# A change to a kernel

A Trainium2 kernel in Tile. Each change is traced through the code before it is run; then its result is given, and at the end why.

## The inputs

From the reference program:

~~~python
D_MODEL = 1024
BATCH = 1
SEQ = 512
DEPTH = 1
CHUNK = 64
ATT_HEADS = 8
HEAD_DIM = 64
ATT_WIDTH = ATT_HEADS * HEAD_DIM
LRU_WIDTH = D_MODEL - ATT_WIDTH
LRU_BLOCKS = 8
LRU_BLOCK_DIM = LRU_WIDTH // LRU_BLOCKS
CONV_WIDTH = 4
LRU_C = 8.0
Q_BLOCK = 128
N_GROUPS = 4
EXPERTS_PER_GROUP = 8
TOP_K_INNER = 2
D_EXPERT = 256
RMS_EPS = 1e-6
IN_SIZES = (ATT_WIDTH, ATT_WIDTH, ATT_WIDTH, ATT_HEADS, LRU_WIDTH, LRU_WIDTH)
IN_COLS = sum(IN_SIZES)
kernel_name = 'hymba_fox_rglru_hmoe_block'
_drawn_inputs = setup_inputs
def setup_inputs(seed: int = 0) -> dict:
    key = jax.random.key(seed)
    ks = jax.random.split(key, 24)
    nrm = jax.random.normal
    L, D, G, E, F = DEPTH, D_MODEL, N_GROUPS, EXPERTS_PER_GROUP, D_EXPERT
    a0 = jax.random.uniform(ks[10], (L, LRU_WIDTH), minval=0.9, maxval=0.999)
    sig = a0 ** (1.0 / LRU_C)
    lam = jnp.log(sig) - jnp.log1p(-sig)
    return {
        'x': nrm(ks[0], (BATCH, SEQ, D), jnp.float32),
        'mix_norm': 1.0 + 0.05 * nrm(ks[1], (L, D), jnp.float32),
        'w_in': nrm(ks[2], (L, D, IN_COLS), jnp.float32) * D ** -0.5,
        'b_forget': jnp.linspace(1.0, 6.0, ATT_HEADS, dtype=jnp.float32) + 0.1 * nrm(ks[3], (L, ATT_HEADS), jnp.float32),
        'conv_w': nrm(ks[4], (L, CONV_WIDTH, LRU_WIDTH), jnp.float32) * CONV_WIDTH ** -0.5,
        'conv_b': 0.02 * nrm(ks[5], (L, LRU_WIDTH), jnp.float32),
        'w_a': nrm(ks[6], (L, LRU_BLOCKS, LRU_BLOCK_DIM, LRU_BLOCK_DIM), jnp.float32) * LRU_BLOCK_DIM ** -0.5,
        'b_a': 0.02 * nrm(ks[7], (L, LRU_BLOCKS, LRU_BLOCK_DIM), jnp.float32),
        'w_x': nrm(ks[8], (L, LRU_BLOCKS, LRU_BLOCK_DIM, LRU_BLOCK_DIM), jnp.float32) * LRU_BLOCK_DIM ** -0.5,
        'b_x': 0.02 * nrm(ks[9], (L, LRU_BLOCKS, LRU_BLOCK_DIM), jnp.float32),
        'lru_lambda': lam,
        'w_out': nrm(ks[11], (L, D, D), jnp.float32) * D ** -0.5,
        'ffn_norm': 1.0 + 0.05 * nrm(ks[12], (L, D), jnp.float32),
        'w_group': nrm(ks[13], (L, D, G), jnp.float32) * D ** -0.5,
        'b_group': 0.01 * nrm(ks[14], (L, G), jnp.float32),
        'w_inner': nrm(ks[15], (L, G, D, E), jnp.float32) * D ** -0.5,
        'b_inner': 0.01 * nrm(ks[16], (L, G, E), jnp.float32),
        'w_gate': nrm(ks[17], (L, G, E, D, F), jnp.float32) * D ** -0.5,
        'w_up': nrm(ks[18], (L, G, E, D, F), jnp.float32) * D ** -0.5,
        'w_down': nrm(ks[19], (L, G, E, F, D), jnp.float32) * F ** -0.5,
        'final_norm': 1.0 + 0.05 * nrm(ks[20], (D,), jnp.float32),
    }
def setup_inputs(seed=0):
    import zlib
    import numpy as np
    out = dict(_drawn_inputs(seed))
    spreads = {}
    factors = {'b_a': 29.923, 'b_x': 6.488, 'b_group': 3.851, 'b_inner': 3.699}
    for name, (base, spread) in spreads.items():
        noise = np.random.default_rng([zlib.crc32(name.encode()), seed]).standard_normal(out[name].shape)
        drawn = base * np.exp(spread * noise) if base else spread * noise
        out[name] = __import__('jax').numpy.asarray(drawn.astype(out[name].dtype))
    for name, factor in factors.items():
        out[name] = (out[name] * factor).astype(out[name].dtype)
    return out
~~~

## The kernel

This version passes the check below. Parts that the changes do not touch are left out, as marked.

~~~python
from contextlib import ExitStack
import concourse.bass as bass
import concourse.tile as tile
from concourse import mybir
from concourse._compat import with_exitstack
from concourse.masks import make_identity
F32 = mybir.dt.float32
F32R = mybir.dt.float32r
BF16 = mybir.dt.bfloat16
F16 = mybir.dt.float16
I32 = mybir.dt.int32
AF = mybir.ActivationFunctionType
ALU = mybir.AluOpType
AX = mybir.AxisListType
PSUM = bass.MemoryType.PSUM
P = 128
D = 1024
T = 512
NT = T // P
KT = D // P
NH = 8
DH = 64
NG = 4
EG = 8
NE = NG * EG
NS = NE - EG
F = 256
CAP = 32
EPS = 1e-6
H2S = 2.0 ** 16
CS = 2.0 ** 15
C1 = 2.0 ** 11
NRING = 12
SLOT = 2080
NRING_M = 4
NRING_B = 2
# ... lines 37 to 43 stand in the diff
                 w_out, ffn_norm, w_group, b_group, w_inner, b_inner, w_gate, w_up, w_down, final_norm, out):
    nc = tc.nc
    def pool(name, bufs=1, **kw):
        return tc.alloc_tile_pool(name=name, bufs=bufs, reuse_waits="tile", **kw)
    pinned = [0]
    def pin(ins, level=1):
        if pinned[0] >= level:
            tc.keep_in_program_order(ins)
        return ins
    def mm(out_, lhsT, rhs, start, stop):
        pin(nc.tensor.matmul(out=out_, lhsT=lhsT, rhs=rhs, start=start, stop=stop))
    def mm3(out_, lhs, rhs, start, stop):
        (ah, al), (bh, bl) = lhs, rhs
        mm(out_, ah, bh, start, False)
        mm(out_, ah, bl, False, False)
        mm(out_, al, bh, False, stop)
    def tr(out_, in_, n=P):
        pin(nc.tensor.transpose(out=out_, in_=in_, identity=ident[0:n, 0:n]))
    def tt(out_, a, b, op):
        return pin(nc.vector.tensor_tensor(out=out_, in0=a, in1=b, op=op), 2)
    def ts(out_, a, s1, op0, s2=None, op1=ALU.bypass):
        pin(nc.vector.tensor_scalar(out=out_, in0=a, scalar1=s1, scalar2=s2, op0=op0, op1=op1), 2)
    def stt(out_, a, s, b, op0, op1):
        pin(nc.vector.scalar_tensor_tensor(out=out_, in0=a, scalar=s, in1=b, op0=op0, op1=op1), 2)
    def tt_copy(out_, a):
        pin(nc.vector.tensor_copy(out=out_, in_=a), 2)
    def act(out_, in_, func, **kw):
        pin(nc.scalar.activation(out=out_, in_=in_, func=func, **kw), 2)
    def split(hi, lo, src, eng=None):
        act(hi, src, AF.Copy)
        if eng is None:
            return tt(lo, src, hi.bitcast(F32), ALU.subtract)
        return eng.tensor_tensor(out=lo, in0=src, in1=hi.bitcast(F32), op=ALU.subtract)
    def load(out_, in_):
        return tc.keep_in_program_order(nc.sync.dma_start(out=out_, in_=in_))
    def newton(y, t, v):
        tt(t, y, y, ALU.mult)
        stt(t, t, -0.5, v, ALU.mult, ALU.mult)
        stt(y, t, 1.5, y, ALU.add, ALU.mult)
    def rsqrt(ssq, seed_act):
        shape = list(ssq.shape)
        v, y, t = (work.tile(shape, F32, name=f"rs_{i}", tag=f"rs_{i}{shape[1]}", bufs=2) for i in range(3))
        ts(v, ssq, 1.0 / D, ALU.mult, EPS, ALU.add)
        if seed_act:
            act(y, ssq, AF.Sqrt, scale=1.0 / D, bias=eps[:, 0:1])
            nc.vector.reciprocal(out=y, in_=y)
            newton(y, t, v)
        else:
            ts(y.bitcast(I32), v.bitcast(I32), -0.5, ALU.mult, float(0x5F3759DF), ALU.add)
            for _ in range(3):
                newton(y, t, v)
        return y
    def log1p_half(e, tag):
        shape = list(e.shape)
        s, s2, a = (work.tile(shape, F32, name=f"lp_{i}", tag=f"{tag}{i}") for i in range(3))
        ts(s, e, 2.0, ALU.add)
        nc.vector.reciprocal(out=s, in_=s)
# ... lines 101 to 107 left out
    def bc(ap, shape, axis):
        return ap.unsqueeze(axis).broadcast_to(list(shape))
    keep = pool("keep")
    small = pool("small", bufs=2)
    hold = pool("hold", bufs=3)
    work = pool("work")
    ring = pool("ring", bufs=NRING, side="right")
    attn = pool("attn", side="right")
    ps = pool("ps", space=PSUM)
    def psum(tag):
        return ps.tile([P, 512], F32, name="ps_" + tag, tag=tag, bufs={"mm": 2, "tr": 2, "lg": 3, "pv": 1}[tag])
    def slot(dt=F32):
        return ring.tile([P, SLOT], dt, name="slot", tag="slot")
# ... lines 121 to 124 left out
    def w4(name, shape=None, dt=F32):
        return work.tile(shape or [P, D], dt, name=name, tag="w4", bufs=2)
    def w2(name, shape=None, dt=F32):
        return work.tile(shape or [P, T], dt, name=name, tag="w2", bufs=6)
    def hold8():
        return hold.tile([P, 2048], F32R, name="hold8", tag="hold8")
    xs = keep.tile([P, NT, D], F32, name="xs")
# ... lines 132 to 159 left out
    ident = keep.tile([P, P], F32, name="ident")
# ... lines 161 to 167 left out
    def norm_x(t):
# ... lines 169 to 171 left out
        inv = rsqrt(ssq, True)
# ... lines 173 to 176 left out
    def transpose_h(t, h):
        for kk in range(2):
            pt = psum("tr")
# ... lines 180 to 216 left out
    for r0, n, src in ((0, 16, conv_w[0].rearrange("w (c p) -> (w c) p", p=P)),
                       (16, 4, conv_b[0].rearrange("(c p) -> c p", p=P)),
                       (20, 4, b_a[0].rearrange("(c b) j -> c (b j)", b=2)),
                       (24, 4, b_x[0].rearrange("(c b) j -> c (b j)", b=2)),
                       (28, 4, lru_lambda[0].rearrange("(c p) -> c p", p=P))):
# ... lines 222 to 256 left out
    iota1 = keep.tile([P, CAP], F16, name="iota1")
    nc.gpsimd.tensor_copy(out=iota1, in_=iota_f)
    before = work.tile([P, EG, EG], BF16, name="before")
# ... lines 260 to 289 left out
    def run(gen):
        for _ in gen:
            pass
# ... lines 293 to 318 left out
        act(ti_, ti_, AF.Sqrt, scale=0.25)
# ... lines 320 to 331 left out
        act(g2, g2, AF.Tanh, scale=0.7978845608028654)
# ... lines 333 to 348 left out
    pt = psum("tr")
# ... lines 350 to 355 left out
    act(el, el, AF.Exp, scale=-1.0)
# ... lines 357 to 374 left out
    lf = work.tile([P, NT, NH], F32, name="lf", bufs=1)
# ... lines 376 to 379 left out
        act(ef, ef, AF.Exp, scale=-1.0)
# ... lines 381 to 383 left out
    def cumulate():
        pc = psum("lg")
# ... lines 386 to 391 left out
    def cumulate_q():
        pt = psum("tr")
# ... lines 394 to 418 left out
        for kk in range(2):
# ... lines 420 to 461 left out
    def logits(qb, hd):
# ... lines 463 to 474 left out
        nc.vector.reduce_max(out=nb, in_=pl[:, 0:n], axis=AX.X, negate=True)
        ts(nb, nb, c1, ALU.subtract, c1, ALU.add)
        pe = w2("pe")
        act(pe[:, 0:n], pl[:, 0:n], AF.Exp, bias=nb[:, 0:1], accum_out=sm)
        return pe, sm
    def normalize(qb, pe, sm):
        n = (qb + 1) * P
        nc.vector.reciprocal(out=sm, in_=sm)
        ts(pe[:, 0:n], pe[:, 0:n], sm[:, 0:1], ALU.mult)
    def transpose_p(qb, pe):
        n = (qb + 1) * P
        pt = psum("tr")
        for kt in range(qb + 1):
            tr(pt[:, kt * P:(kt + 1) * P], pe[:, kt * P:(kt + 1) * P])
        pT = w2("pT")
        act(pT[:, 0:n], pt[:, 0:n], AF.Copy)
        return pT
    pvs, oTs = {}, {}
    def weigh(qb, hp, pTs):
        if hp == 0:
            pvs[qb] = psum("pv")
        pv = pvs[qb]
        for kt in range(qb + 1):
            for hh in range(2):
                hd = hp * 2 + hh
                mm(pv[hh * DH:(hh + 1) * DH, hp * P:(hp + 1) * P], vv[:, kt, hd * DH:(hd + 1) * DH],
                   pTs[hh][:, kt * P:(kt + 1) * P], kt == 0, kt == qb)
        if hp == 3:
            oT = work.tile([P, 2, 4, P], F32R, name="oT", bufs=1)
            oTs[qb] = [oT[:, i] for i in range(2)]
            split(oTs[qb][0], oTs[qb][1], pv.rearrange("p (c t) -> p c t", t=P))
    def fill_att(qb):
        for n in range(2):
            yield from out_unit(lambda k: [o[:, k, :] for o in oTs[qb]], wa[n], qb, n)
    lg = work.tile([P, NT, NG + NE], F32, name="lg")
    pos1 = keep.tile([P, NT, NG, EG], F16, name="pos1")
    c16 = keep.tile([P, NT, NG, 3, EG], F16, name="c16")
    over = small.tile([P, 2], F32, name="over", bufs=1)
    cnt = [small.tile([P, NS], F32, name=f"cnt{i}", bufs=1) for i in range(2)]
    h2h, h2l, moe = [], [], []
    def fill_router(t):
        ssq = work.tile([P, 1], F32, name="ssq", bufs=2)
        x_kp = xs[:, t, :].rearrange("t (p k) -> t k p", k=KT)
        h2T = w4("h2T", [P, KT, P])
        act(h2T.rearrange("p k t -> p (k t)"), xs[:, t, :], AF.Square, accum_out=ssq)
        for kk in range(2):
            pt = psum("tr")
            for k in range(4):
                tr(pt[:, k * P:(k + 1) * P], x_kp[:, kk * 4 + k, :])
            if kk:
                act(h2T[:, 4:8, :], pt.rearrange("p (k t) -> p k t", t=P), AF.Copy)
            else:
                nc.vector.tensor_copy(out=h2T[:, 0:4, :], in_=pt.rearrange("p (k t) -> p k t", t=P))
        yield
        inv = rsqrt(ssq, False)
        yield
        pr = psum("tr")
        for k in range(KT):
# ... lines 533 to 539 stand in the diff
            h2h.extend([a[:, 0:D], a[:, D:]])
        if t == 0:
            c = hold.tile([P, 4 * D], F16, name="h2l", tag="hold8")
            h2l.extend([c[:, i * D:(i + 1) * D] for i in range(4)])
# ... lines 544 to 561 stand in the diff
        tt(c[:, :, :, 0], c[:, :, :, 0], bc(before[:, 0:n, 0:n], sh, 1), ALU.mult)
        pin(nc.vector.reduce_sum(out=r, in_=c.rearrange("p t e i f -> p t e (i f)"), axis=AX.X), 2)
    def route(hf):
# ... lines 565 to 586 stand in the diff
        mm(pr[:, 0:NE], stri, mf[:, 0, :], True, True)
        mm(pr[:, NE:2 * NE], onesb, mf[:, 0, :], True, False)
        mm(pr[:, NE:2 * NE], stri, mf[:, 1, :], False, True)
        pn = pr[:, 2 * NE:2 * NE + NS]
        mm(pn, onesb, mf[:, 0, EG:], True, False)
        mm(pn, onesb, mf[:, 1, EG:], False, True)
        if hf:
            tt(cnt[1], pn, cnt[0], ALU.add)
        else:
            tt_copy(cnt[0], pn)
        stt(pos1[:, tl], pr[:, 0:2 * NE].rearrange("p (t g e) -> p t g e", t=2, g=NG), 1.0, msk, ALU.add, ALU.mult)
# ... lines 598 to 621 stand in the diff
        stt(o1, o1, C1, cp[:, :, 1], ALU.mult, ALU.subtract)
        ts(cp[:, :, 2], o1, C1, ALU.mult)
        sh = [P, 2, NG, 3 * EG]
        tt(c16[:, tl].rearrange("p t g i e -> p t g (i e)"), bc(go, sh, 3),
           bc(cp.rearrange("p t i e -> p t (i e)"), sh, 2), ALU.mult)
        yield
    flex, urgent = [fill_gate(), fill_lru()], []
    def fill(units, n):
        while n and units:
            try:
                next(units[0])
                n -= 1
            except StopIteration:
                units.pop(0)
    def after(qb):
        yield from fill_att(qb)
        while lru_parts[0] < 8 + 2 * (qb + 1):
            fill(flex, 1)
        yield from fill_router(qb)
        if qb % 2:
            yield from route(qb // 2)
    items = [(qb, hd) for qb in range(NT) for hd in range(NH)]
    st = {}
    pairs = [(qb, hp) for qb in range(NT) for hp in range(4)]
    stage_q(*pairs[0])
    for i in range(len(items) + 3):
        if i >= PIN_FROM:
            pinned[0] = 1
# ... lines 650 to 655 left out
        if 0 <= i - 2 < len(items):
            st[i - 2].append(transpose_p(items[i - 2][0], st[i - 2][0]))
        if 0 <= i - 3 < len(items):
# ... lines 659 to 661 left out
            if hd == NH - 1 and qb < NT - 1:
                urgent.append(after(qb))
# ... lines 664 to 668 left out
    moe.append(pool("moe", bufs=2, side="right"))
    ident16 = moe[0].tile([P, P], F16, name="ident16", bufs=1)
    nc.gpsimd.tensor_copy(out=ident16, in_=ident)
    slotid = []
    bdm = moe[0].tile([P, 3, 4], F32, name="bdm", bufs=1)
    for i in range(3):
        nc.gpsimd.memset(bdm[:, i], 0.5 / CS / C1 ** i)
    affine(bdm, ALU.is_ge, 0.0, 0, [[0, 3], [-CAP, 4]], 1)
    affine(bdm, ALU.is_ge, 0.0, CAP - 1, [[0, 3], [CAP, 4]], -1)
# ... lines 678 to 680 left out
    slotid.append(moe[0].tile([P, NS // 4], F32, name="slotid", bufs=1))
# ... lines 682 to 685 left out
    ring_b = []
    def pst(tag):
        return psum({"gu": "mm", "gz": "lg", "y": "tr", "tr": "pv"}[tag])
    n_chunk = [0]
    first_load = []
    def chunk():
        i = n_chunk[0] % (NRING + NRING_M + NRING_B)
        n_chunk[0] += 1
        if i >= NRING + NRING_M:
            return ring_b[0].tile([P, 2048], F32, name="slot_b", tag="slot_b", bufs=NRING_B)
        if 8 <= i < 8 + NRING_M:
            return moe[0].tile([P, 2048], F32, name="slot_m", tag="slot_m", bufs=NRING_M)
# ... lines 698 to 700 left out
    def first_rank(g):
        return 0 if g == LIGHT else g * EG
# ... lines 703 to 705 left out
    def experts(g, q):
        if g == 0:
            return [slice(q * 4 + e, q * 4 + e + 1) for e in range(4)]
        r0 = first_rank(g) + q * 4
        lds, vals = nc.values_load_multi_w_load_instructions(
            ids[0][0:1, r0:r0 + 4], engines=[mybir.EngineType.SP], min_val=EG, max_val=NE - 1,
            skip_runtime_bounds_check_because="the ranks of the experts are a permutation, whatever the tokens")
        for ld in lds:
            tc.keep_in_program_order(ld)
        return [bass.ds(v, 1) for v in vals]
    def load_gate_up(ex, kc=2):
        gu = [[None] * 4 for _ in range(KT)]
        ec = 4 // kc
        for k in range(0, KT, kc):
            for e in range(0, 4, ec):
                w = chunk().rearrange("p (e u k f) -> p e u k f", e=ec, u=2, k=kc)
                for e2 in range(ec):
                    for u, src in ((0, wg_v), (1, wu_v)):
                        ld = load(w[:, e2, u], src[ex[e + e2]].rearrange("o p k f -> (o p) k f")[:, k:k + kc])
                        if not first_load:
                            first_load.append(ld)
                            tc.add_manual_dep(ld.ins, last_split[-1].ins.name,
                                              mybir.DependencyInfo(mybir.DependencyClass.NoSync,
                                                                   mybir.DependencyReason.SCHED_ONLY),
                                              reason="the slots go to the output weights first")
                for k2 in range(kc):
                    for e2 in range(ec):
                        gu[k + k2][e + e2] = w[:, e2, :, k2]
        return gu
    def load_down(ex, halves=False):
        dn = [[[], []] for _ in range(2)]
        if halves:
            for n in range(2):
                for j in range(2):
                    w = chunk().rearrange("p (e d) -> p e d", e=4)
                    for e in range(4):
                        load(w[:, e], wd_v[ex[e]].rearrange("o r d -> (o r) d")[j * P:(j + 1) * P, n * 512:(n + 1) * 512])
                        dn[n][j].append(w[:, e])
            return dn
        for j in range(2):
            for e in range(0, 4, 2):
                w = chunk().rearrange("p (e d) -> p e d", e=2)
                for e2 in range(2):
                    load(w[:, e2], wd_v[ex[e + e2]].rearrange("o r d -> (o r) d")[j * P:(j + 1) * P])
                    for n in range(2):
                        dn[n][j].append(w[:, e2, n * 512:(n + 1) * 512])
        return dn
    posp, rank1 = [], []
    def sort_parts():
        def y_tile(i, shape, dt):
            return ring_b[0].tile(shape, dt, name=f"srt{i}", tag=f"y{i}", bufs=2)
        io = iota1[:, 0:NS]
        sq2 = [P, NS, NS]
        key = y_tile(0, [P, NS], F32)
        cmp_ = y_tile(1, sq2, F16)
        stt(key, cnt[1], float(CAP), io, ALU.mult, ALU.add)
        tt(cmp_, bc(key, sq2, 1), bc(key, sq2, 2), ALU.is_le)
        rank1.append(moe[0].tile([P, NS], F32, name="rank1", bufs=1))
        pin(nc.vector.reduce_sum(out=rank1[0], in_=cmp_, axis=AX.X), 2)
        yield
        oh = y_tile(1, sq2, F16)
        tt(oh, bc(rank1[0], sq2, 1), bc(io, sq2, 2), ALU.is_equal)
        ex = y_tile(0, sq2, F16)
        tt(ex[0:1], oh[0:1], bc(io[0:1], [1, NS, NS], 1), ALU.mult)
        ids.append(moe[0].tile([1, NS], I32, name="ids", bufs=1))
        idf = moe[0].tile([1, NS], F32, name="idf", tag="cj", bufs=1)
        pin(nc.vector.reduce_sum(out=idf, in_=ex[0:1], axis=AX.X), 2)
        ts(ids[0], idf, float(EG - 1), ALU.add)
        yield
        light = cnt[0]
        stt(light, rank1[0], float(EG), cnt[0], ALU.is_le, ALU.mult)
        p1 = pos1.rearrange("p t g e -> p t (g e)")[:, :, EG:]
        more = y_tile(0, [P, 2, NS], F16)
        stt(more, p1[:, 2:4], 0.0, bc(light, [P, 2, NS], 1), ALU.is_gt, ALU.mult)
        tt(p1[:, 2:4], p1[:, 2:4], more, ALU.add)
        for hf in range(2):
# ... lines 782 to 794 stand in the diff
        parts = gather_parts(g, hf)
# ... lines 796 to 802 stand in the diff
            s_[h] = moe[0].tile([P, 2, EG, CAP], F32R, name=f"s{h}", bufs=1)
            s16[h] = moe[0].tile([P, 2, EG, CAP], F16, name=f"s16{h}", bufs=1)
            for t in range(2):
                tt(s16[h][:, t], bc(iota1, [P, EG, CAP], 1), bc(place_of(g, 2 * h + t), [P, EG, CAP], 2), ALU.is_equal)
            for t in range(2):
                act(s_[h][:, t], s16[h][:, t], AF.Copy)
        yield s16
        xt = (ring_b if hf else moe)[0].tile([P, KT, EG, CAP], F32, name=f"xg{hf}", bufs=1)
        yield xt
# ... lines 812 to 824 stand in the diff
                tt(dst, src, bc(g8s[:, kk * 2:kk * 2 + 2], [P, 2, 256], 2), ALU.mult)
            yield
    def gate_up(pg, xt, gu, q, ks):
        for k in ks:
            for e in range(4):
                mm(pg[e * CAP:(e + 1) * CAP, :], xt[:, k, q * 4 + e, :],
                   gu[k][e], k == 0, k == KT - 1)
    def places(g, q, hfs, s16):
        n = NS * 3 if g else 12
        pt = pst("gz")
        pc = pst("tr")[:, 0:n] if len(hfs) > 1 else pt[:, 2 * P:2 * P + n]
        sq = [(2 * h + t, s16[h][:, t, q * 4:q * 4 + 4, :].rearrange("p e c -> p (e c)")) for h in hfs for t in range(2)]
        rows = [slice(e * CAP, (e + 1) * CAP) for e in range(4)]
        for i, (t, v) in enumerate(sq):
            for r in rows:
                mm(pt[r, i * P:(i + 1) * P], v[:, r], ident16, True, True)
        for i, (t, v) in enumerate(sq):
            c = c16[:, t, 1:].rearrange("p g i e -> p (g i e)") if g else c16[:, t, 0, :, q * 4:q * 4 + 4]
            for r in rows:
                mm(pc[r], v[:, r], c, i == 0, i == len(sq) - 1)
        sT = {}
        for i, h in enumerate(hfs):
            sT[h] = ring_b[0].tile([P, 2, P], F32R, name=f"sT{h}", bufs=1)
            act(sT[h], pt[:, 2 * i * P:2 * (i + 1) * P].rearrange("p (t s) -> p t s", t=2), AF.Copy)
        cw = moe[0].tile([P, 1], F32, name=f"cw{hfs[0]}")
        if g:
            sh = [P, NG - 1, 3, EG]
            cj = moe[0].tile(sh, F32, name="cj", bufs=1)
            r0 = first_rank(g) + q * 4
            for i in range(3):
                stt(cj[:, :, i], rank1[0].rearrange("p (g e) -> p g e", e=EG), slotid[0][:, r0 // 4:r0 // 4 + 1],
                    pc.rearrange("p (g i e) -> p g i e", i=3, e=EG)[:, :, i], ALU.is_equal, ALU.mult)
            cs = moe[0].tile([P, 3], F32, name="cs", bufs=1)
            nc.vector.reduce_sum(out=cs, in_=cj.rearrange("p g i e -> p i g e"), axis=AX.XY)
            tt(cs, cs, sc3, ALU.mult)
            nc.vector.reduce_sum(out=cw, in_=cs, axis=AX.X)
        else:
            cj = moe[0].tile([P, 3, 4], F32, name="cj", bufs=1)
            tt(cj, pc.rearrange("p (i e) -> p i e", i=3), bdm, ALU.mult)
            nc.vector.reduce_sum(out=cw, in_=cj, axis=AX.XY)
        return sT, cw
    def hidden(pg, cw):
        hg = moe[0].tile([P, F], F32, name="hg", bufs=1)
        act(hg, pg[:, 0:F], AF.Tanh, scale=0.5)
        stt(hg, hg, 1.0, pg[:, 0:F], ALU.add, ALU.mult)
        stt(hg, pg[:, F:2 * F], cw[:, 0:1], hg, ALU.mult, ALU.mult)
        return hg
    def hidden_T(hg, pt=None, c0=0):
        pt = pst("tr") if pt is None else pt
        for j in range(2):
            for e in range(4):
                mm(pt[e * CAP:(e + 1) * CAP, c0 + j * P:c0 + (j + 1) * P],
                   hg[:, j * P + e * CAP:j * P + (e + 1) * CAP], ident, True, True)
        hgT = moe[0].tile([P, 2, P], F32, name="hgT")
        tt_copy(hgT, pt[:, c0:c0 + 2 * P].rearrange("p (j s) -> p j s", j=2))
        return hgT
    def down_mm(py, hgT, dn, n, js=(0, 1)):
        for j in js:
            for e in range(4):
                mm(py[e * CAP:(e + 1) * CAP, :], hgT[:, j, e * CAP:(e + 1) * CAP], dn[n][j][e], j == 0, j == 1)
        return py
    def split_y(py):
        y = [ring_b[0].tile([P, 512], F32R, name=f"y{i}", bufs=2) for i in range(2)]
        split(y[0], y[1], py)
        return y
    def down(hgT, dn, n):
        return split_y(down_mm(pst("y"), hgT, dn, n))
    def scatter_to(pz, y, sT, start=True):
        for t in range(2):
            for i in range(2):
                mm(pz[t], sT[:, t, :], y[i], start and i == 0, i == 1)
    def scatter_mm(y, sT):
        pz = [pst("gz") for _ in range(2)]
        scatter_to(pz, y, sT)
        return pz
    def scatter_add(pz, t, n):
        sl = xs[:, t, n * 512:(n + 1) * 512]
        tt(sl, sl, pz, ALU.add)
    def scatter(y, sT, hf, n):
        pz = scatter_mm(y, sT)
        for t in range(2):
            scatter_add(pz[t], 2 * hf + t, n)
    out_v = out[0].rearrange("(t p) d -> p t d", p=P)
    def square_out(t, n, src):
        sl = slice(n * 512, (n + 1) * 512)
        act(yo[t][:, sl], src, AF.Square, accum_out=sso[t // 2][:, n, t % 2:t % 2 + 1])
        if n == 0:
            nc.gpsimd.tensor_tensor(out=yo[t][:, sl], in0=src, in1=gfin[:, sl], op=ALU.mult)
    def write_out(t, n, i1, src):
        sl = slice(n * 512, (n + 1) * 512)
        if n == 0:
            act(yo[t][:, sl], yo[t][:, sl], AF.Copy, scale=i1[:, t % 2:t % 2 + 1])
        else:
            stt(yo[t][:, sl], src, i1[:, t % 2:t % 2 + 1], gfin[:, sl], ALU.mult, ALU.mult)
        nc.sync.dma_start(out=out_v[:, t, sl], in_=yo[t][:, sl])
    fin = []
    def rsqrt_parts(hf):
        v, y, t = (fin[0][:, 4 + 3 * hf + i] for i in range(3))
        tt(t, sso[hf][:, 0], sso[hf][:, 1], ALU.add)
        act(y, t, AF.Sqrt, scale=1.0 / D, bias=eps[:, 0:1])
        ts(v, t, 1.0 / D, ALU.mult, EPS, ALU.add)
        yield y
        pin(nc.vector.reciprocal(out=y, in_=y), 2)
        yield
        tt(t, y, y, ALU.mult)
        yield
        stt(t, t, -0.5, v, ALU.mult, ALU.mult)
        yield
        stt(y, t, 1.5, y, ALU.add, ALU.mult)
# ... lines 934 to 940 stand in the diff
    r3 = fill_router(3)
    pg0 = pst("gu")
    next(g00)
    next(g00)
    next(r3)
    next(g00)
# ... lines 947 to 972 stand in the diff
        else:
            gu0(int(o[0]), int(o[1]))
    pinned[0] = 1
    held = []
    for i, (g, q) in enumerate(quads[:-1]):
        light = g == LIGHT
        pgs = [pg0, pg1] if i == 0 else [pst("gu") for _ in range(1 if light else 2)]
        def gu_k(hf, ks):
            gate_up(pgs[hf], sx[g, hf][1], gus[i], q, ks)
        def load_next():
            ex = experts(*quads[i + 1])
            gus[i + 1] = load_gate_up(ex, 4)
            dns[i + 1] = load_down(ex, i + 2 == len(quads))
        if light:
            gu_k(0, [0])
            held.pop()()
            gu_k(0, range(1, 5))
            sT, cw = places(g, q, (0, 1), sx[g, 0][0])
            gu_k(0, range(5, KT))
            hgT = hidden_T(hidden(pgs[0], cw))
            load_next()
            y0 = down(hgT, dns[i], 0)
            y1 = down(hgT, dns[i], 1)
            for hf in range(2):
                scatter(y0, sT[hf], hf, 0)
            def rest(y=y1, sT=sT):
                for hf in range(2):
                    scatter(y, sT[hf], hf, 1)
# ... lines 1001 to 1006 stand in the diff
                    gu_k(hf, [k])
                if k == 0:
                    held.pop()()
            gu_k(0, range(4, KT))
        sT0, cw0 = places(g, q, (0,), st_[0])
        hg0 = hidden(pgs[0], cw0)
        gu_k(1, range(4, KT - 1))
        hgT0 = hidden_T(hg0)
        gu_k(1, [KT - 1])
        sT1, cw1 = places(g, q, (1,), st_[1])
# ... lines 1017 to 1022 stand in the diff
        y01 = down(hgT0, dns[i], 1)
        py10 = down_mm(pst("y"), hgT1, dns[i], 0)
        scatter(y00, sT0[0], 0, 0)
        scatter(y01, sT0[0], 0, 1)
        if q == 1 and g + 1 != LIGHT:
            sx[g + 1, 1] = gather(g + 1, 1)
        y10 = split_y(py10)
        y11 = down(hgT1, dns[i], 1)
        def rest(y10=y10, y11=y11, sT=sT1[1]):
            scatter(y10, sT, 1, 0)
            scatter(y11, sT, 1, 1)
# ... lines 1034 to 1043 stand in the diff
        if k == 0:
# ... lines 1045 to 1052 stand in the diff
    fin.append(moe[0].tile([P, 10, 2], F32, name="fin", tag="rank1", bufs=1))
    sso = [fin[0][:, 2 * hf:2 * hf + 2] for hf in range(2)]
    pinned[0] = 2
# ... lines 1056 to 1104 stand in the diff
        pps = pool("pps", bufs=2, space=PSUM)
        h2T = [slot()[:, 0:4 * T].rearrange("p (k t) -> p k t", t=T) for _ in range(2)]
        for t in range(NT):
            hf_ = slot()[:, 0:D].rearrange("p (k d) -> p k d", d=P)
            tt(hf_, kd(h2h[t]).bitcast(F32), kd(h2l[t]), ALU.add)
            for k in range(KT):
                pt = pps.tile([P, 512], F32, name="pt")
                tr(pt[:, 0:P], hf_[:, k, :])
                ts(h2T[k // 4][:, k % 4, t * P:(t + 1) * P], pt[:, 0:P], g8s[:, k:k + 1], ALU.mult)
        wj_v = w_down[0].rearrange("g e (j p) d -> (g e) p j d", p=P)
        ov_v = slot()[:, 0:NT * NE].rearrange("p (t e) -> p t e", e=NE)
        c_v = [c16[:, :, :, i, :].rearrange("p t g e -> p (t g) e") for i in range(3)]
        ov3 = ov_v.rearrange("p t (g e) -> p (t g) e", e=EG)
        ts(ov3, c_v[2], 1.0 / C1, ALU.mult)
        for i in (1, 0):
            tt(ov3, ov3, c_v[i], ALU.add)
            ts(ov3, ov3, 1.0 / (C1 if i else CS), ALU.mult)
        stt(ov3, pos1.rearrange("p t g e -> p (t g) e"), float(CAP), ov3, ALU.is_gt, ALU.mult)
        w = [slot()[:, 0:2048].rearrange("p (k f) -> p k f", f=F) for _ in range(2)]
        wdn = slot()[:, 0:2048].rearrange("p (j d) -> p j d", d=D)
        hT_ = slot()[:, 0:2 * T].rearrange("p (j t) -> p j t", t=T)
        with tc.For_i(0, NE, 1) as e:
            for dst, src in ((w[0], wg_v), (w[1], wu_v), (wdn, wj_v)):
                nc.sync.dma_start(out=dst, in_=src[bass.ds(e, 1)].rearrange("o p a b -> (o p) a b"))
            for j in range(2):
                pp = [pps.tile([P, 512], F32, name=f"pp{i}", bufs=1) for i in range(2)]
                for i in range(2):
                    for k in range(KT):
                        mm(pp[i], w[i][:, k, j * P:(j + 1) * P], h2T[k // 4][:, k % 4, :], k == 0, k == KT - 1)
                act(hT_[:, j, :], pp[0], AF.Tanh, scale=0.5)
                stt(hT_[:, j, :], hT_[:, j, :], 1.0, pp[0], ALU.add, ALU.mult)
                stt(hT_[:, j, :], pp[1], 0.5, hT_[:, j, :], ALU.mult, ALU.mult)
            for t in range(NT):
                for n in range(2):
                    py = pps.tile([P, 512], F32, name="pyd")
                    for j in range(2):
                        mm(py, hT_[:, j, t * P:(t + 1) * P], wdn[:, j, n * 512:(n + 1) * 512], j == 0, j == 1)
                    sl = xs[:, t, n * 512:(n + 1) * 512]
                    stt(sl, py, ov_v[:, t, bass.ds(e, 1)], sl, ALU.mult, ALU.add)
        gfin = slot()[:, 0:D]
        nc.sync.dma_start(out=gfin, in_=final_norm.partition_broadcast(P))
        for hf in range(2):
            for t in range(2 * hf, 2 * hf + 2):
                for n in range(2):
                    square_out(t, n, xs[:, t, n * 512:(n + 1) * 512])
            nn = rsqrt_parts(hf)
            ii = next(nn)
            run(nn)
            for t in range(2 * hf, 2 * hf + 2):
                for n in range(2):
                    write_out(t, n, ii, xs[:, t, n * 512:(n + 1) * 512])
        pps.release()
    ring_b[0].release()
    moe[0].release()
    ring.release()
    for p_ in (hold, small, keep):
# ... lines 1161 to 1163 left out
_OUT = ((1, T, D), 'float32')
def kernel(**inputs):
# ... lines 1166 to 1174 left out
    shape, dtype = _OUT
# ... lines 1176 to 1180 left out
~~~

## The check

Each version is built for the chip and then run in the instruction-level simulator with its race detector on. The run must end, and the outputs must be finite and agree with the reference within bounds. A version can fail by a data race, a semaphore race, a deadlock, NaN or inf, wrong values, a read of memory that it has not written, or a refusal by the build. The simulator fills memory that was never written with NaN and refuses most reads of bytes that still belong to an earlier tile. Tile gives a tile its slot at its first write; tiles of one tag take their slots in the order in which the code first writes them, while other ready work may be reordered; a deadlock over slots is found when the kernel is built.

## Change 1, to the kernel above

~~~diff
--- before.py
+++ after.py
@@ -37,7 +37,7 @@
 FLEX = "22222213311010010100010001034021512"
 URGENT = "00010000000212103031111211002103020"
 PIN_FROM = 28
-FIRST = "00 01 02 03 rank 04 05 weights sort gather sort 06 10 11 gather sort 12 gather sort 07 13 gather sort"
+FIRST = "00 01 02 03 04 05 rank 06 07 gather gather 10 11 sort gather 12 13 weights gather"
 LOG1P = [1.0 / (2 * k + 1) for k in range(1, 8)]
 @with_exitstack
 def block_kernel(ctx, tc, x, mix_norm, w_in, b_forget, conv_w, conv_b, w_a, b_a, w_x, b_x, lru_lambda,
@@ -533,7 +533,7 @@
             mm(pr[:, 0:NG + NE], h2T[:, k, :], wr[:, k, :], k == 0, k == KT - 1)
         stt(lg[:, t, :], pr[:, 0:NG + NE], inv[:, 0:1], br, ALU.mult, ALU.add)
         yield
-        invs = work.tile([P, 1], F32, name="invs", bufs=2)
+        invs = (moe[0] if t == 3 else work).tile([P, 1], F32, name="invs", bufs=1 if t == 3 else 2)
         ts(invs, inv, H2S, ALU.mult)
         if t % 2 == 0:
             a = hold8()
@@ -544,18 +544,13 @@
         hi, lo = kd(h2h[t]), kd(h2l[t])
         act(hi, x_kp, AF.Copy, scale=invs[:, 0:1])
         if t == 3:
-            v = kd(w4("h2s"))
-            act(v, x_kp, AF.Copy, scale=invs[:, 0:1])
-            nc.gpsimd.tensor_tensor(out=lo, in0=v, in1=hi.bitcast(F32), op=ALU.subtract)
-        else:
-            stt(lo, x_kp, invs[:, 0:1], hi.bitcast(F32), ALU.mult, ALU.subtract)
+            yield
+        stt(lo, x_kp, invs[:, 0:1], hi.bitcast(F32), ALU.mult, ALU.subtract)
         yield
     def kd(ap):
         return ap.rearrange("p (k d) -> p k d", d=P)
-    def rt(n, name, tag=None):
-        return work.tile([P, 2, n], F32, name=name, tag=tag or name, bufs=1)
-    def ranks(r, v, n):
-        c = work.tile([P, 2, n, 2, n], BF16, name="cmp", tag="si", bufs=1)
+    def ranks(r, v, n, two_bytes):
+        c = two_bytes([P, 2, n, 2, n], BF16, "cmp")
         sh = [P, 2, n, n]
         for i, op in ((0, ALU.is_equal), (1, ALU.is_gt)):
             tt(c[:, :, :, i], bc(v, sh, 2), bc(v, sh, 3), op)
@@ -565,22 +560,35 @@
         tl = slice(2 * hf, 2 * hf + 2)
         s4d = [P, 2, NG, EG]
         lgg = lg[:, tl, 0:NG]
-        go = rt(NG, "go")
-        il, o1, o2 = (rt(EG, name, f"lf{i}") for i, name in enumerate(("il", "o1", "o2")))
-        mg, m1, m2, gw = (rt(1, name) for name in ("mg", "m1", "m2", "gw"))
-        ranks(go, lgg, NG)
-        yield
-        si = work.tile(s4d, F32, name="si", bufs=1)
+        def two_bytes(shape, dt, name):
+            if hf:
+                return moe[0].tile(shape, dt, name=name, tag="hgT", bufs=2)
+            return work.tile(shape, dt, name=name, tag="msk" if name == "msk" else "si", bufs=1)
+        small_ = moe[0].tile([P, 136], F32, name="rt", tag="hg", bufs=1) if hf else work.tile([P, 136], F32, name="rt", bufs=1)
+        at = [0]
+        def rt(n):
+            at[0] += 2 * n
+            return small_[:, at[0] - 2 * n:at[0]].rearrange("p (t n) -> p t n", t=2)
+        go = rt(NG)
+        il, o1, o2 = (rt(EG) for _ in range(3))
+        mg, m1, m2, gw = (rt(1) for _ in range(4))
+        eg = rt(NG)
+        si = rt(NE).rearrange("p t (g e) -> p t g e", e=EG)
+        ranks(go, lgg, NG, two_bytes)
+        yield
         for t in range(2):
             stt(si[:, t], bc(go[:, t], [P, NG, EG], 2), 0.0,
                 lg[:, 2 * hf + t, NG:].rearrange("p (g e) -> p g e", e=EG), ALU.is_equal, ALU.mult)
         pin(nc.vector.reduce_sum(out=il, in_=si.rearrange("p t g e -> p t e g"), axis=AX.X), 2)
         ts(go, go, 0.0, ALU.is_equal)
-        ranks(o1, il, EG)
-        yield
-        msk = work.tile(s4d, BF16, name="msk", bufs=1)
+        ranks(o1, il, EG, two_bytes)
+        yield
+        msk = two_bytes(s4d, BF16, "msk")
         for t in range(2):
             stt(msk[:, t], bc(o1[:, t], [P, NG, EG], 1), 2.0, bc(go[:, t], [P, NG, EG], 2), ALU.is_lt, ALU.mult)
+        pin(nc.vector.reduce_max(out=mg, in_=lgg, axis=AX.X), 2)
+        tt(eg, lgg, mg.broadcast_to([P, 2, NG]), ALU.subtract)
+        act(eg, eg, AF.Exp)
         yield
         pr = psum("tr")
         mf = msk.rearrange("p t g e -> p t (g e)")
@@ -598,24 +606,20 @@
         yield
         ts(o2, o1, 1.0, ALU.is_equal)
         ts(o1, o1, 0.0, ALU.is_equal)
-        nc.vector.reduce_max(out=m1, in_=il, axis=AX.X)
+        pin(nc.vector.reduce_max(out=m1, in_=il, axis=AX.X), 2)
         tt(il, il, o2, ALU.mult)
-        nc.vector.reduce_sum(out=m2, in_=il, axis=AX.X)
-        nc.vector.reduce_max(out=mg, in_=lgg, axis=AX.X)
-        eg = rt(NG, "eg")
-        tt(eg, lgg, mg.broadcast_to([P, 2, NG]), ALU.subtract)
-        act(eg, eg, AF.Exp)
-        nc.vector.reduce_sum(out=gw, in_=eg, axis=AX.X)
+        pin(nc.vector.reduce_sum(out=m2, in_=il, axis=AX.X), 2)
+        pin(nc.vector.reduce_sum(out=gw, in_=eg, axis=AX.X), 2)
         tt(m2, m2, m1, ALU.subtract)
         act(m2, m2, AF.Exp)
         ts(m1, m2, 1.0, ALU.add)
         tt(m1, m1, gw, ALU.mult)
-        nc.vector.reciprocal(out=m1, in_=m1)
+        pin(nc.vector.reciprocal(out=m1, in_=m1), 2)
         tt(m2, m2, m1, ALU.mult)
         tt(o1, o1, m1.broadcast_to([P, 2, EG]), ALU.mult)
         tt(o2, o2, m2.broadcast_to([P, 2, EG]), ALU.mult)
         tt(o1, o1, o2, ALU.add)
-        cp = work.tile([P, 2, 3, EG], F16, name="cp", tag="si", bufs=1)
+        cp = two_bytes([P, 2, 3, EG], F16, "cp")
         ts(cp[:, :, 0], o1, CS, ALU.mult)
         stt(o1, o1, CS, cp[:, :, 0], ALU.mult, ALU.subtract)
         ts(cp[:, :, 1], o1, C1, ALU.mult)
@@ -782,13 +786,16 @@
             nc.vector.reduce_max(out=over[:, hf:hf + 1], in_=pos1[:, 2 * hf:2 * hf + 2].rearrange("p t g e -> p (t g e)"),
                                  axis=AX.X)
         posp.append(moe[0].tile([P, NT, NS], F16, name="posp", bufs=1))
-        for r0 in range(0, NS, EG):
-            sh = [P, NT, EG, NS]
-            v = y_tile(0, sh, F16)
-            tt(v, bc(p1, sh, 2), bc(oh[:, r0:r0 + EG], sh, 1), ALU.mult)
-            with nc.allow_low_precision(reason="one number of a sum isn't zero"):
-                pin(nc.vector.reduce_sum(out=posp[0][:, :, r0:r0 + EG], in_=v, axis=AX.X), 2)
-            yield
+        yield
+    def sort_places(g):
+        r0 = first_rank(g)
+        t_ = ring_b[0].tile([P, 5, EG, NS], F16, name="sp", tag="y0", bufs=2)
+        sh = [P, NT, EG, NS]
+        p1 = pos1.rearrange("p t g e -> p t (g e)")[:, :, EG:]
+        tt(t_[:, 0], bc(rank1[0], [P, EG, NS], 1), bc(iota1[:, r0:r0 + EG], [P, EG, NS], 2), ALU.is_equal)
+        tt(t_[:, 1:], bc(p1, sh, 2), bc(t_[:, 0], sh, 1), ALU.mult)
+        with nc.allow_low_precision(reason="one number of a sum isn't zero"):
+            pin(nc.vector.reduce_sum(out=posp[0][:, :, r0:r0 + EG], in_=t_[:, 1:], axis=AX.X), 2)
     def place_of(g, t):
         return pos1[:, t, 0] if g == 0 else posp[0][:, t, first_rank(g):first_rank(g) + EG]
     def gather(g, hf):
@@ -796,7 +803,7 @@
         got = next(parts), next(parts)
         run(parts)
         return got
-    def gather_parts(g, hf):
+    def gather_parts(g, hf, by_act=False):
         hfs = (0, 1) if g == LIGHT else (hf,)
         s16, s_ = {}, {}
         for h in hfs:
@@ -812,13 +819,13 @@
         for kk in range(4):
             pg = pst("gz")
             for k in range(2):
-                terms = [(h, t, i) for h in hfs for t in range(2) for i in range(2)]
+                terms = [(h, t, i) for h in hfs for t in range(2) for i in ((0, 1), (1, 0))[t]]
                 for h, t, i in terms:
                     mm(pg[:, k * 256:(k + 1) * 256], kd((h2l, h2h)[i][2 * h + t])[:, kk * 2 + k, :],
                        (s16, s_)[i][h][:, t].rearrange("p e c -> p (e c)"), (h, t, i) == terms[0], (h, t, i) == terms[-1])
             dst = xt[:, kk * 2:kk * 2 + 2].rearrange("p k e c -> p k (e c)")
             src = pg.rearrange("p (k s) -> p k s", k=2)
-            if kk % 2:
+            if kk % 2 or by_act:
                 for k in range(2):
                     act(dst[:, k], src[:, k], AF.Copy, scale=g8s[:, kk * 2 + k:kk * 2 + k + 1])
             else:
@@ -934,7 +941,7 @@
         yield
     pinned[0] = 1
     gus, dns = {}, {}
-    gus[0] = load_gate_up(experts(0, 0), 4)
+    gus[0] = load_gate_up(experts(0, 0), 2)
     run(fill_att(3))
     g00 = gather_parts(0, 0)
     sx = {(0, 0): (next(g00), next(g00))}
@@ -947,26 +954,29 @@
     next(r3)
     next(g00)
     next(r3)
+    pinned[0] = 2
     r1 = route(1)
+    next(r3)
     for _ in range(3):
         next(r1)
-    run(r3)
     pg1 = pst("gu")
     def gu0(hf, *ks):
         gate_up((pg0, pg1)[hf], sx[0, hf][1], gus[0], 0, ks)
-    g01 = gather_parts(0, 1)
+    g01 = gather_parts(0, 1, True)
     for o in FIRST.split():
         if o == "rank":
             next(r1)
             s01 = next(g01)
-        elif o == "weights":
-            run(r1)
+            run(r3)
             work.release()
             ring_b.append(pool("ring_b"))
             dns[0] = load_down(experts(0, 0))
             sx[0, 1] = s01, next(g01)
+        elif o == "weights":
+            run(r1)
+        elif o == "sort":
             srt = sort_parts()
-        elif o == "sort":
+            next(srt)
             next(srt)
         elif o == "gather":
             next(g01)
@@ -1001,6 +1011,17 @@
             held.append(rest)
             continue
         st_ = [sx[g, hf][0] for hf in range(2)]
+        if i == 1:
+            run(srt)
+            ovf = small.tile([P, 1], F32, name="ovf", bufs=1)
+            ones_ = small.tile([P, 1], F32, name="ones_", bufs=1)
+            nc.vector.memset(ones_, 1.0)
+            tt(ovf, over[:, 0:1], over[:, 1:2], ALU.max)
+            ts(ovf, ovf, float(CAP), ALU.is_gt)
+            pt = pst("tr")
+            mm(pt[0:1, 0:1], ovf, ones_, True, True)
+            ovi = small.tile([1, 1], I32, name="ovi", bufs=1)
+            nc.vector.tensor_copy(out=ovi, in_=pt[0:1, 0:1])
         if i:
             for k in range(4):
                 for hf in range(2):
@@ -1017,6 +1038,7 @@
         hg1 = hidden(pgs[1], cw1)
         load_next()
         if q == 1:
+            sort_places(g + 1)
             sx[g + 1, 0] = gather(g + 1, 0)
         y00 = down(hgT0, dns[i], 0)
         hgT1 = hidden_T(hg1)
@@ -1034,10 +1056,6 @@
         held.append(rest)
     i, (g, q) = len(quads) - 1, quads[-1]
     h0, h1 = slice(0, 512), slice(512, D)
-    pz = []
-    def place_x(t, tag):
-        pz.append(psum(tag))
-        mm(pz[t], ident, xs[:, t, h1], True, False)
     pg = pst("gu")
     for k in range(KT):
         gate_up(pg, sx[g, 0][1], gus[i], q, [k])
@@ -1045,8 +1063,6 @@
             held.pop()()
         if k == 2:
             sT, cw = places(g, q, (0, 1), sx[g, 0][0])
-        if k >= 4:
-            place_x(k - 4, "pv" if k == 7 else "lg")
     gfin = ring_b[0].tile([P, D], F32, name="gfin", tag="xg1", bufs=1)
     nc.sync.dma_start(out=gfin, in_=final_norm.partition_broadcast(P))
     yo = [slot()[:, 0:D] for _ in range(NT)]
@@ -1056,49 +1072,46 @@
     hg = hidden(pg, cw)
     act(warm, eps, AF.Sqrt)
     hgT = hidden_T(hg, psum("tr"))
-    py = psum("mm")
-    down_mm(py, hgT, dns[i], 0, [0])
-    down_mm(py, hgT, dns[i], 0, [1])
-    y0 = split_y(py)
-    pa = [psum("mm"), psum("tr")]
+    py0 = psum("mm")
+    down_mm(py0, hgT, dns[i], 0, [0])
+    down_mm(py0, hgT, dns[i], 0, [1])
+    y0 = split_y(py0)
+    py1 = psum("tr")
+    down_mm(py1, hgT, dns[i], 1, [0])
+    pa, pb = ([psum("lg"), psum(tag)] for tag in ("lg", "mm"))
     scatter_to(pa, y0, sT[0])
     for t in range(2):
         scatter_add(pa[t], t, 0)
-    pb = [psum("mm"), psum("tr")]
     scatter_to(pb, y0, sT[1])
     for t in range(2):
         square_out(t, 0, xs[:, t, h0])
     for t in range(2):
         scatter_add(pb[t], 2 + t, 0)
+    down_mm(py1, hgT, dns[i], 1, [1])
+    y1 = split_y(py1)
     for t in range(2, 4):
         square_out(t, 0, xs[:, t, h0])
-    py = psum("mm")
-    down_mm(py, hgT, dns[i], 1, [0])
-    down_mm(py, hgT, dns[i], 1, [1])
-    y1 = split_y(py)
-    rs = [rsqrt_parts(hf) for hf in range(2)]
-    for hf in range(2):
-        scatter_to(pz[2 * hf:2 * hf + 2], y1, sT[hf], False)
-        for t in range(2 * hf, 2 * hf + 2):
-            square_out(t, 1, pz[t])
-    for hf in range(2):
-        inv = next(rs[hf])
-        run(rs[hf])
-        for t in range(2 * hf, 2 * hf + 2):
-            write_out(t, 1, inv, pz[t])
-            write_out(t, 0, inv, None)
+    pc, pd = ([psum("lg"), psum(tag)] for tag in ("mm", "tr"))
+    scatter_to(pc, y1, sT[0])
+    scatter_to(pd, y1, sT[1])
+    n0, n1 = (rsqrt_parts(hf) for hf in range(2))
+    for t in range(2):
+        scatter_add(pc[t], t, 1)
+        square_out(t, 1, xs[:, t, h1])
+    for t in range(2):
+        scatter_add(pd[t], 2 + t, 1)
+    i0 = next(n0)
+    run(n0)
+    for t in range(2, 4):
+        square_out(t, 1, xs[:, t, h1])
+    write_out(0, 1, i0, xs[:, 0, h1])
+    i1 = next(n1)
+    run(n1)
     for t in range(NT):
-        act(xs[:, t, h1], pz[t], AF.Copy)
+        if t:
+            write_out(t, 1, (i0, i1)[t // 2], xs[:, t, h1])
+        write_out(t, 0, (i0, i1)[t // 2], None)
     pinned[0] = 0
-    ovf = small.tile([P, 1], F32, name="ovf", bufs=1)
-    ones_ = small.tile([P, 1], F32, name="ones_", bufs=1)
-    nc.vector.memset(ones_, 1.0)
-    tt(ovf, over[:, 0:1], over[:, 1:2], ALU.max)
-    ts(ovf, ovf, float(CAP), ALU.is_gt)
-    pt = pst("tr")
-    mm(pt[0:1, 0:1], ovf, ones_, True, True)
-    ovi = small.tile([1, 1], I32, name="ovi", bufs=1)
-    nc.vector.tensor_copy(out=ovi, in_=pt[0:1, 0:1])
     ps.release()
     n_over = nc.values_load(ovi[0:1, 0:1], min_val=0, max_val=P)
     with tc.If(n_over > 0):
~~~

### Trace

1. Hunks, in order.
 - `FIRST`: new order of the first quad's work.
 - `fill_router`: for t = 3, `invs` moves to `moe`; a new yield; `stt` replaces the `h2s` copy and the gpsimd subtract.
 - `route`: for hf = 1, temporaries move to `moe` under tags "hg" and "hgT"; `eg` moves a stage earlier.
 - `sort_parts`: the `posp` loop moves to `sort_places(g)`, tag "y0" of `ring_b`.
 - `gather_parts`: `by_act`; the term order for t = 1 is reversed.
 - Start: kc goes from 4 to 2; `pinned[0] = 2`; `work.release()` moves to "rank", and "sort" makes `srt`.
 - Quad loop: at `i == 1`, `run(srt)` and the overflow test with a PSUM "pv" tile; `sort_places(g + 1)` at q = 1.
 - Tail: `place_x` goes; h1 is scattered into `xs`; PSUM tags are reshuffled.

2. Generator counts. `r3` has had three `next` calls and stands past `lg`; the added `next(r3)` writes `invs` and `hi` and stops at the new yield. `run(r3)` inside "rank" writes `lo`. All four "gather" words come after "rank", so `h2l[3]` exists before `kd((h2l, h2h)[i][...])` reads it. `next(g01)` gives `s01`, then `xt`, then four kk steps; four "gather" words match. "10 11" need k = 0, 1 (kk = 0) and "12 13" need k = 2, 3 (kk = 1), both gathered by then.

3. Does `work.release()` come too early for `r1`? Three `next` calls plus "rank" reach the `pos1` stage; the last stage runs at "weights". It reads `il`, `o1`, `o2`, `m1`, `m2`, `gw`, `go` and `eg`, all slices of `small_`, which is in `moe` for hf = 1, and `cp`, a `two_bytes` tile, in `moe` too. `lg` and `before` are in `work`, but `lgg` is now last read at `tt(eg, lgg, ...)`, third stage. Nothing of `work` is read after the release.

4. Size of `rt`: per t, 4 + 3·8 + 4·1 + 4 + 32 = 68, and twice that is 136, exactly `[P, 136]`; 544 bytes against `hg`'s 1024. The tag "hgT" takes `cmp`, `cmp`, `msk`, `cp` over 2 slots: `msk` follows the first `cmp`'s last read and `cp` the second's. The largest, `cmp` with n = 8, is 256 BF16, or 512 bytes, below `hgT`'s 1024. The order is serial, so each slot is free when asked for.

5. kc = 2: four k steps times two e steps is 8 chunks of 2·2·2·256 = 2048 elements. With 4 it was 2·4 = 8. Chunk numbers keep their pools: 0-7 in `ring`, 8-11 in `slot_m`.

6. `sort_places`: `t_[:, 0]` is `rank1[j] == iota1[r0 + e]`, the rows that `oh` held; 5·8·24·2 = 1920 bytes fits the 2048 of `y0`. Its call at i = 1 follows `held.pop()()` in the `if i:` block, so no `y` tile is still awaiting a later reader there. The same holds at i = 3 and i = 5.

7. `run(srt)` at i = 1. "sort" makes two `next(srt)` calls, so the generator stands after `ids`. What remains begins with `light` and then
 `more = y_tile(0, [P, 2, NS], F16)`, which is a `ring_b` tile with `tag="y0"`, `bufs=2`. Who holds the two slots of "y0" at that point? Quad i = 0 is (0, 0), not light. Its `split_y` calls, each `name=f"y{i}", bufs=2`, come in the order y00, y01, y10, y11. Before the end of i = 0, `scatter(y00, ...)` and `scatter(y01, ...)` have been issued, which frees two slots for y10 and y11. The last two are read only in `rest`, which is put in `held` and not run.

8. When does `rest` run? In iteration i = 1 at
 `if k == 0: held.pop()()`
 inside `if i:`. The added block `if i == 1: run(srt) ...` stands before that. So when the code reaches `more`, both "y0" slots belong to y10 and y11, whose only readers are matmuls written further on. First writes of one tag keep code order, so `more` cannot take a slot ahead of y10 or y11.

9. Could the DVE write simply be postponed? `stt(more, ...)` is pinned only at level 2, and `pinned[0]` is 1 here, so by itself it could wait while PE goes on to `rest`. That alone would be harmless. The same block, however, also holds
 `mm(pt[0:1, 0:1], ovf, ones_, True, True)`, and `mm` pins at level 1: `tc.keep_in_program_order`. PE must therefore issue this matmul before `gu_k(hf, [0])` and before the scatters of `held.pop()()`.

10. What does that matmul need? `ovf` is `max(over[:, 0:1], over[:, 1:2])`. `over[:, 1:2]` is the `reduce_max` over `pos1[:, 2:4]`, written in the code after `tt(p1[:, 2:4], p1[:, 2:4], more, ALU.add)`; `p1` is a view of `pos1`. So the chain is: slot for `more`, `more`, `p1`, `over`, `ovf`, PE matmul. The slot needs a release of y10 (`y[0]`), which needs the scatter matmuls of `rest`; those stand behind the PE matmul in its kept order. This is a cycle: the slot waits for the scatter, the scatter for the overflow matmul, and the matmul for the slot.

11. Is there a way out? Tag sharing: sort's `tag=f"y{i}"` equals `split_y`'s tile name, used as the tag where none is given (the final `gfin` uses `tag="xg1"` in the same way for `xg{hf}`). With separate tags there would be no wait; the printed naming points to sharing. Could y10 have been read sooner? Only `rest` takes it. In the earlier code the whole sort ran inside `FIRST`, before any `y` tile, and the overflow matmul came after everything, so neither end of the cycle existed.

12. Remaining places, briefly. `pt = pst("tr")` is the "pv" bank, last read by i = 0's `hgT1` copy or its `places`, both earlier. Tail: "lg" has three bufs and `pa`, `pb` take two, then `pc`, `pd` two more after the scatter adds; "mm" for `pb[1]` follows `py0`; `pd[1]` on "tr" follows `py1`, read by `split_y`. Order there is feasible. `write_out(t, 1, ..., xs[:, t, h1])` reads `xs` after `scatter_add`. `warm` and `yo` are untouched.

13. Weighing: the cycle in steps 7 to 10 depends on no schedule, only on slots, code order of the tag and the kept PE order, and it is met while the kernel is being built, ahead of any run. No other fault turned up. The forecast is a deadlock over the "y0" slots.

Verdict before the run: it deadlocks (chance of passing: 4 in 100).

### Result

The version deadlocked.

~~~text
DeadlockException: Deadlock detected!
Tile srt0_2997 (needed by I-2998, InstTensorScalarPtr from kernel.py::67) is waiting for a slot of tag 'y0' of pool 'ring_b' (bufs=2); all of that tag's slots are held by y0_2977, y0_2990.
Tile slot_3184 (needed by I-3185, InstDMACopy from kernel.py::78) is waiting for a slot of tag 'slot' (without tag= or offset=, a tile's tag is its name) of pool 'ring' (bufs=12); all of that tag's slots are held by slot_2879, slot_2882, slot_2885, slot_2888, slot_2897, slot_2900, slot_2903, slot_2906, slot_2909, slot_2912, slot_3166, slot_3169.
If the tiles on a line above must be live at the same time, raise bufs= for their tag or give some of them another tag.
  line 1190, in kernel: with tile.TileContext(nc) as tc:
~~~

## Trying a fix

Steps 7 to 10 found it: `srt0_2997` is `more` in `run(srt)`, and `y0_2977` and `y0_2990` are the halves of y10 and y11 still awaited by `rest`. The line on `slot_3184` follows from the stopped PE queue. The sort's end and overflow matmul must stand behind `held.pop()()`, yet before `sort_places`.

~~~diff
--- before.py
+++ after.py
@@ -1012,4 +1012,11 @@
             continue
         st_ = [sx[g, hf][0] for hf in range(2)]
+        if i:
+            for k in range(4):
+                for hf in range(2):
+                    gu_k(hf, [k])
+                if k == 0:
+                    held.pop()()
+            gu_k(0, range(4, KT))
         if i == 1:
             run(srt)
@@ -1023,11 +1030,4 @@
             ovi = small.tile([1, 1], I32, name="ovi", bufs=1)
             nc.vector.tensor_copy(out=ovi, in_=pt[0:1, 0:1])
-        if i:
-            for k in range(4):
-                for hf in range(2):
-                    gu_k(hf, [k])
-                if k == 0:
-                    held.pop()()
-            gu_k(0, range(4, KT))
         sT0, cw0 = places(g, q, (0,), st_[0])
         hg0 = hidden(pgs[0], cw0)
~~~

The scatters of `rest` now precede the overflow matmul in PE's kept order, so y10 and y11 give up their "y0" slots without it. `posp` still exists before `sort_places(1)`, and the "pv" bank is free between the last `hgT1` copy and the next `hidden_T`. No tile or byte is added. What remains is a second fault behind the build's stop, in the early releases or in the reshuffled tail banks; the counts there look sound. Chance of passing: 77 in 100.

The patched version passed the check.

The run confirms that with the block behind `held.pop()()` the kernel builds and passes, so nothing hid behind the deadlock for this check; the patched version was not run on a chip. It cures the fault and keeps every part of the change. The block now also stands behind `gu_k(0, range(4, KT))`, an order the cure does not need: directly after the k loop the pop already precedes it. The sentence before the patch asks too much in saying that both parts must stand behind the pop, yet before `sort_places`. With the tags kept, only the overflow matmul has to follow the pop, since by step 9 the unpinned write of `more` could wait alone, and only the sort's end has to precede `sort_places`. No run here tried that smaller move.

## Why change 1 failed

Tiles of one tag are first written in code order, and each, once all of that tag's slots are held, needs a slot that an earlier tile has given up. An instruction kept in program order must therefore never depend on a tile that still waits for a slot, where that slot can be freed only after a later kept instruction of the same engine has been issued. Before the change the whole sort ran within `FIRST`, ahead of every `split_y` tile, and the overflow matmul followed the last scatters, so no such dependence could close.

On a chip. The build stops while the instructions are being ordered, so no program exists and nothing reaches a chip.

The trace in hindsight. The forecast was right, by the true cause; steps 7 to 10 decided it.

Step 1: "`eg` moves a stage earlier" is false: it moves two, from the fifth stage of `route` to the third.

Steps 7 and 8: "read only in `rest`" and "whose only readers are matmuls" are false. The subtract in `split` also reads `hi.bitcast(F32)`; the scatters are merely the last readers.

Step 12: "`pa`, `pb` take two" is false: `pa` takes two "lg" tiles and `pb` one, three in all; `pc` and `pd` then take two. Also "or its `places`" is false: with one hf, `pc` lies in `pt`, so quad 0's `places` never touches "pv".

The result settles step 11's doubt over shared tags: the message names tag 'y0' for both kinds of tile. Step 6's indices i = 3 and i = 5 rest on the left-out order of `quads`. The patched version bears out step 13: no other fault turned up in the check.

To carry over. When a block moves into a software-pipelined loop, list the deferred readers that still hold slots of each tag it first writes, and check whether any instruction kept in program order ahead of those readers depends on the new tile.
